# A change to a kernel

A Trainium2 kernel in raw Bass for eight cores. Each change is traced through the code before it is run; then its result is given, and at the end why.

## The inputs

From the reference program:

~~~python
D_MODEL = 1024
BATCH = 2
SEQ = 8192
DEPTH = 1
GRID_W = 64
D_MIX = D_MODEL
D_ATT = D_MIX // 2
D_HG = D_MIX - D_ATT
ATT_HEADS = 8
ATT_HEAD_DIM = D_ATT // ATT_HEADS
HG_HEADS = 4
HG_HEAD_DIM = D_HG // HG_HEADS
WIN_ROWS_MAX = 8
WIN_COLS = 16
Q_BLOCK_W = 16
K_BLOCK_W = 32
HG_CHUNK = 64
IN_WIDTHS = (D_ATT, D_ATT, D_ATT, D_ATT, D_HG, D_HG, D_HG, D_HG, D_HG)
D_IN = sum(IN_WIDTHS)
LN_EPS = 1e-5
RMS_EPS = 1e-6
DEEPNORM_ALPHA = (2.0 * DEPTH) ** 0.25
DEEPNORM_BETA = (8.0 * DEPTH) ** -0.25
def setup_inputs(seed: int = 0) -> dict:
    key = jax.random.key(seed)
    ks = jax.random.split(key, 12)
    x = jax.random.normal(ks[0], (BATCH, SEQ, D_MODEL), jnp.float32)
    col_scale = np.ones((D_IN,), np.float32)
    off = np.cumsum((0,) + IN_WIDTHS)
    col_scale[off[2]:off[3]] = DEEPNORM_BETA
    col_scale[off[7]:off[8]] = DEEPNORM_BETA
    w_in = jax.random.normal(ks[1], (DEPTH, D_MODEL, D_IN), jnp.float32) * (D_MODEL ** -0.5) * jnp.asarray(col_scale)
    b_in = 0.02 * jax.random.normal(ks[2], (DEPTH, D_IN), jnp.float32)
    rpb = 0.1 * jax.random.normal(ks[3], (DEPTH, ATT_HEADS, 2 * WIN_ROWS_MAX - 1, 2 * WIN_COLS - 1), jnp.float32)
    lb_fwd_logits = 0.5 * jax.random.normal(ks[4], (DEPTH + 1, D_HG), jnp.float32)
    lb_bwd_logits = 0.5 * jax.random.normal(ks[5], (DEPTH + 1, D_HG), jnp.float32)
    hg_norm_gain = 1.0 + 0.02 * jax.random.normal(ks[6], (DEPTH, D_HG), jnp.float32)
    w_out = jax.random.normal(ks[7], (DEPTH, D_MIX, D_MODEL), jnp.float32) * (D_MIX ** -0.5) * DEEPNORM_BETA
    b_out = 0.02 * jax.random.normal(ks[8], (DEPTH, D_MODEL), jnp.float32)
    ln_gain = 1.0 + 0.02 * jax.random.normal(ks[9], (DEPTH, D_MODEL), jnp.float32)
    ln_bias = 0.02 * jax.random.normal(ks[10], (DEPTH, D_MODEL), jnp.float32)
    return {"x": x, "w_in": w_in, "b_in": b_in, "rpb": rpb,
            "lb_fwd_logits": lb_fwd_logits, "lb_bwd_logits": lb_bwd_logits,
            "hg_norm_gain": hg_norm_gain, "w_out": w_out, "b_out": b_out,
            "ln_gain": ln_gain, "ln_bias": ln_bias}
~~~

## The kernel

This version passes the check below. Parts that the changes do not touch are left out, as marked.

~~~python
import numpy as np
from contextlib import ExitStack
import concourse.bass as bass
import concourse.mybir as mybir
from concourse.bass_utils import run_bass_kernel_spmd
F32 = mybir.dt.float32
BF16 = mybir.dt.bfloat16
U8 = mybir.dt.uint8
AF = mybir.ActivationFunctionType
ALU = mybir.AluOpType
NCORES = 8
SEQ = 8192
DM = 1024
HALO = 512
NLOC = 2048
NTOK = NLOC + 2 * HALO
NT = NTOK // 128
ALPHA = 2.0 ** 0.25
LN_EPS = 1e-5
RMS_EPS = 1e-6
NEG = -30000.0
# ... lines 22 to 28 stand in the diff
JO = (0, 3, 1, 2)
TP = (0, 1, 2, 2)
TYPES = (0, 2, 1)
TW = 896
def kt_w(kt):
    return 16 * (KT_Q[kt][1] - KT_Q[kt][0])
def unit(n):
    d, s = n // 20, n % 20
    gi, h = s // 4, s % 4
    return d, (gi if d == 0 else 5 - gi), h, gi >= 1
def loc(n):
    if n < 0:
        return 0
    return 16 * (n // 20) + max(0, n % 20 - 3)
def build_nc():
    nc = bass.Bass("TRN2", target_bir_lowering=False)
    d_xT = nc.dram_tensor("xT", [DM, NTOK], F32, kind="ExternalInput").ap()
    d_xN = nc.dram_tensor("xN", [NLOC, DM], F32, kind="ExternalInput").ap()
# ... lines 47 to 59 left out
    def A(name, shape, dtype, at=None):
        nb = int(np.prod(shape[1:])) * {F32: 4, BF16: 2, U8: 1}[dtype]
        off = pos[0] if at is None else at
        if at is None:
            pos[0] = off + (nb + 63) // 64 * 64
        assert off + nb <= SIZE, (name, off, nb)
        return nc.alloc_sbuf_tensor_at(name, list(shape), dtype, offset=abase + off)
    PS = nc.alloc_psum_tensor("ps", [128, 2, 512], F32)
    PV = [nc.alloc_psum_tensor(f"pv{i}", [128, 2, 512], F32) for i in range(2)]
    PR = [nc.alloc_psum_tensor(f"pr{i}", [128, 512], F32) for i in range(2)]
    BZ, BQ = PS[:, 0, :], PS[:, 1, :]
    BY = PV[0]
    BT, BA = PV[1][:, 0, :], PV[1][:, 1, :]
    BV, BO = PR[0][:, :], PR[1][:, :]
    def bkv(n):
        return PV[0][:, 0, :] if n < 20 else BV
    CST = A("cst", [128, NCST], F32)
    DER = A("der", [128, 44], F32)
    LBT = A("lbt", [128, 8], F32)
    IDENT = A("ident", [128, 128], BF16)
    ONESF = A("onesf", [128, 128], F32)
    M64 = A("m64", [128, 512], BF16)
    MSK = [A(f"msk{d}", [128, 128], U8) for d in range(2)]
    bvh_at = pos[0]
    BVH = A("bvh", [128, 512], F32)
    BO16 = A("bo16", [1, DM], BF16, at=bvh_at)
    ONES16 = A("ones16", [1, 128], BF16)
    OA = A("oa", [128, 4, NLOC], BF16)
    w_at = pos[0]
    W = [A(f"w{i}", [128, 8, 512], BF16) for i in range(5)]
    LNP = A("lnp", [128, 2 * DM], F32, at=w_at)
    STG = A("stg", [128, 2 * TW], F32, at=w_at + 4 * 8192)
    x_at = pos[0]
    XT = A("xt", [128, 6, 8, 512], BF16)
    ra = pos[0]
    NVX = 40 * 512 + 64
    VX = A("vx", [128, NVX], BF16)
# ... lines 97 to 109 stand in the diff
    X = [A(f"x{i}", [128, 520], F32) for i in range(2)]
    Y1 = [A(f"y{i}", [128, 512], F32) for i in range(2)]
    SIG = [A(f"sig{i}", [128, 512], F32) for i in range(2)]
    KE = [A(f"ke{i}", [128, 512], BF16) for i in range(2)]
    QE = [A(f"qe{i}", [128, 512], BF16) for i in range(2)]
    KET = [A(f"ket{i}", [128, 512], BF16) for i in range(2)]
    at_at = pos[0]
    AT = [[A(f"at{d}{i}", [128, 512], BF16) for i in range(2)] for d in range(2)]
    RS = A("rs", [128, 512], F32, at=at_at)
    S16 = [A(f"s16{i}", [128, 512], BF16) for i in range(2)]
    YR = A("yr", [128, 3, 128], F32)
    YC = A("yc", [128, 4, 128], F32)
    TOT = [[A(f"tot{d}{h}", [128, 41], F32, at=4 * C_ID + 192 * (4 * d + h)) for h in range(4)] for d in range(2)]
    PSM = [A(f"psm{i}", [128, 4], F32) for i in range(2)]
    CM = [A(f"cm{i}", [128, 4], F32) for i in range(2)]
    MV = [A(f"mv{i}", [128, 17], F32) for i in range(2)]
    VH = A("vh", [128, 20, 512], BF16)
    QS = A("qs", [128, 4, 4, 512], BF16)
    of_at = pos[0]
    OF = A("of", [128, 4, 4, 512], F32)
    OH = [A(f"oh{i}", [128, 4, 512], BF16, at=x_at + 4096 * i) for i in range(2)]
    GE = [A(f"ge{i}", [128, 512], F32, at=x_at + 5 * 8192 + 2048 * i) for i in range(2)]
    O32 = [A(f"o32{i}", [128, 512], F32, at=x_at + 5 * 8192 + 4096 + 2048 * i) for i in range(2)]
    LNB = [A(f"lnb{i}", [128, DM], F32, at=(x_at + 4 * 8192 + 4096 * i) if i < 2 else (of_at + 3 * 8192 + 4096 * (i - 2)))
           for i in range(4)]
    win = d_win.rearrange("(k p) c -> p k c", p=128)
    wout = d_wout.rearrange("(k p) c -> p k c", p=128)
    xTv = d_xT.rearrange("(k p) t -> p k t", p=128)
    def cc(i):
        return CST[:, i:i + 1]
    def dc(i):
        return DER[:, i:i + 1]
# ... lines 142 to 148 stand in the diff
             "vsc vto vsu vps vke vqe vat vst vvh vo vad vgt2 voh vr vb vag").split()
    with ExitStack() as es:
        S = {n: es.enter_context(nc.semaphore("s_" + n)) for n in names}
        block = es.enter_context(nc.Block())
        def tab_of(u):
            return 3 * (u // 4) + TP[u % 4]
        def nk_of(u):
            return 0 if u // 4 == 3 else (2 if u % 4 == 3 else 1)
        kbank, qbank, gbank = [(20 + i) % 2 for i in range(5)], [25 % 2], [26 % 2]
        at = 27
        for u in range(15):
            kbank += [(at + i) % 2 for i in range(nk_of(u))]
            at += nk_of(u) + 2
            qbank.append((at - 2) % 2)
            gbank.append((at - 1) % 2)
# ... lines 164 to 175 stand in the diff
                    ins = e.matmul(out, lhsT=lhs(k), rhs=rhs(k), start=(k == 0), stop=(k == 7))
                ins.then_inc(sig, 1)
            e.wait_ge(S["wv"], 32)
            for t in range(20):
# ... lines 180 to 186 stand in the diff
                w = lambda k: W[1][:, k, hp * 128:(hp + 1) * 128]
                if i == 0:
                    for half, (g, c0) in enumerate(((0, 256), (5, 0))):
                        for k in range(8):
                            ins = e.matmul(PR[b][:, half * 256:half * 256 + 256], lhsT=w(k), rhs=XT[:, g, k, c0:c0 + 256],
                                           start=(k == 0), stop=(k == 7))
                    ins.then_inc(S["ak"], 1)
# ... lines 194 to 210 stand in the diff
            e.wait_ge(S["wq"], 16)
            qblk(0)
            def scores(u, i):
                hp, j = u // 4, JO[u % 4]
                c = 0
                for kt in STEPS[i]:
                    q0, w = KT_Q[kt][0] * 16, kt_w(kt)
                    for hh in range(2):
                        ins = e.matmul(PS[:, hh, c:c + w],
                                       lhsT=KX[hp % 2][64 * hh:64 * hh + 64, j, kt * 128:(kt + 1) * 128],
                                       rhs=QT[u % 2][64 * hh:64 * hh + 64, q0:q0 + w], start=True, stop=True)
                    c += w
                ins.then_inc(S["sc"], 1)
            def values(u, i):
                hp, j = u // 4, JO[u % 4]
                e.wait_ge(S[("mula", "mulb", "mulc")[i]], u + 1)
                if i == 0 and u == 0:
                    e.wait_ge(S["vva"], 20)
                    e.wait_ge(S["ipool"], 1)
# ... lines 230 to 236 stand in the diff
                    last = len(STEPS[i]) - 1
                    o = (kt * 4 + j) * 512 + hp * 128
                    for nd in range(2):
                        for hh in range(2):
                            lhs = VX[:, o + 64 * hh:o + 64 * hh + 64] if nd == 0 else VX[:, 40 * 512:]
                            ins = e.matmul(PV[u % 2][64 * hh:64 * hh + 64, nd, q0:q0 + w], lhsT=lhs, rhs=P16[i][:, hh, c:c + w],
                                           start=(i == 0 and x == 0), stop=(i == 2 and x == last), skip_group_check=True,
                                           tile_position=(0, 64 * hh))
                    c += w
                ins.then_inc(S["pv"], 1)
            def first(u):
                e.wait_ge(S["qev"], u + 1)
                if u % 4 == 0:
                    e.wait_ge(S["kev"], 5 * (u // 4 + 1))
                if u > 0:
                    e.wait_ge(S["exc"], u)
                scores(u, 0)
# ... lines 254 to 256 left out
            for u in range(16):
# ... lines 258 to 260 left out
                e.wait_ge(S["exa"], u + 1)
# ... lines 262 to 265 left out
                e.wait_ge(S["exb"], u + 1)
# ... lines 267 to 273 left out
            def zblk(n):
                d, g, h, _ = unit(n)
                if n == 0:
                    e.wait_ge(S["wzf"], 16)
                    e.wait_ge(S["xg0l"], 16)
                    e.wait_ge(S["exc"], 16)
                elif n == 20:
                    e.wait_ge(S["wzb"], 16)
                if n > 0:
                    e.wait_ge(S["ae"], n)
                block8(BZ, lambda k: W[4 if d == 0 else 2][:, k, h * 128:(h + 1) * 128], lambda k: XT[:, g, k, :], S["pz"])
            def qhblk(n):
                d, g, h, _ = unit(n)
                if n == 4:
                    e.wait_ge(S["wqh"], 16)
                    e.wait_ge(S["exc"], 16)
                else:
                    e.wait_ge(S["aqv"], loc(n) - 1)
                block8(BQ, lambda k: W[1][:, k, h * 128:(h + 1) * 128], lambda k: XT[:, g, k, :], S["pq"])
            def vblk(T):
                b = 1 if T in (1, 3) else 0
                if T == 0:
                    e.wait_ge(S["wi"], 16)
# ... lines 297 to 303 stand in the diff
            def ghblk(n):
                d, g, h, _ = unit(n)
                x = loc(n) - 16
                if x == 1:
                    e.wait_ge(S["wgh"], 16)
                    e.wait_ge(S["aqv"], 16)
                else:
                    e.wait_ge(S["vgt2"], x - 1)
                block8(BQ, lambda k: W[3][:, k, h * 128:(h + 1) * 128], lambda k: XT[:, g, k, :], S["pg"])
            def omat(n):
                d, g, h, _ = unit(n)
                x = loc(n)
                e.wait_ge(S["vat"], x)
                e.wait_ge(S["gs"], 2 * x)
                if x == 1:
                    e.wait_ge(S["vvh"], 4)
                elif x <= 17:
                    e.wait_ge(S["aof"], x - 1)
                else:
                    e.wait_ge(S["vo"], x - 17)
                for m in range(4):
                    c = slice(m * 128, m * 128 + 128)
                    e.matmul(BO[:, c], lhsT=VH[:, (g % 5) * 4 + m, h * 128:(h + 1) * 128], rhs=AT[d][n % 2][:, c],
                             start=(m == 0), stop=False, skip_group_check=True)
                    ins = e.matmul(BO[:, c], lhsT=S16[n % 2][:, c], rhs=QE[n % 2][:, c], start=False, stop=(m == 3), skip_group_check=True)
                ins.then_inc(S["pO"], 1)
            def tmat(n):
# ... lines 331 to 337 stand in the diff
                    c = slice(m * 128, m * 128 + 128)
                    ins = e.matmul(BT[:, c], lhsT=KE[n % 2][:, c], rhs=IDENT[:, :], start=True, stop=True)
                ins.then_inc(S["pT"], 1)
                if not local:
                    return
                x = loc(n)
                e.wait_ge(S["vqe"], x)
                if x > 1:
                    e.wait_ge(S["vat"], x - 1)
                if x > 18:
                    e.wait_ge(S["alns"], x - 18)
                for m in range(4):
                    for hf in range(2):
                        ks = slice(m * 128 + 64 * hf, m * 128 + 64 * hf + 64)
                        c = slice(m * 128, m * 128 + 128) if hf == d else ks
                        ins = e.matmul(BA[64 * hf:64 * hf + 64, c], lhsT=KE[n % 2][:, ks], rhs=QE[n % 2][:, c], start=True, stop=True,
                                       tile_position=(0, 64 * hf))
                ins.then_inc(S["pA"], 1)
            def kvmat(n):
# ... lines 357 to 361 left out
                for m in range(4):
                    c = slice(m * 128, m * 128 + 128)
# ... lines 364 to 421 left out
        def _(e):
            e.wait_ge(S["lbs"], 1)
            e.activation(out=LBT[:, :], in_=LBT[:, :], func=AF.Exp, scale=-1.0).then_inc(S["lbe"], 1)
            def table(t, hh):
                if hh == 0:
                    e.wait_ge(S["tab"], 16 * (t + 1))
                e.activation(out=T16[t % 2][:, hh, :], in_=STG[:, hh * TW:(hh + 1) * TW], func=AF.Exp).then_inc(S["tabx"], 1)
            xw = {0: "xg0h", 1: "xg1", 3: "xg2", 5: "xg3", 7: "xg4", 9: "xg5l"}
            for t in range(20):
                kt, a = t // 2, t % 2
                g, c0 = (kt + 1) // 2, 256 * ((kt + 1) % 2)
                if a == 0:
                    if kt in xw:
                        e.wait_ge(S[xw[kt]], 16)
                    if kt >= 3:
                        e.wait_ge(S["av"], 2 * (kt - 2))
                e.activation(out=XS[kt % 3][:, :, a, :].rearrange("p k (r c) -> p k r c", c=32),
                             in_=XT[:, g, :, c0:c0 + 256].rearrange("p k (r c) -> p k r c", c=64)[:, :, :, 32 * a:32 * a + 32],
                             func=AF.Identity).then_inc(S["axs"], 1)
            table(0, 0)
            table(0, 1)
            nk = [0]
            def kevac(hp, i):
                nk[0] += 1
                e.wait_ge(S["ak"], nk[0])
                if i == 0 and hp >= 2:
                    e.wait_ge(S["sc"], 12 * (hp - 1))
                b = kbank[nk[0] - 1]
                def wins(dst, r0, src, nr):
                    for aa in range(2):
                        ins = e.activation(
                            out=dst[:, 2 * aa:2 * aa + 2, r0 * 32:(r0 + nr) * 32].rearrange("p b (r c) -> p b r c", c=32),
                            in_=bass.AP(PR[b], src + 24 * aa, [[512, 128], [8, 2], [64, nr], [1, 32]]), func=AF.Identity, bias=cc(C_KA + hp))
                    return ins
                if i == 0:
                    wins(KX[hp % 2], 0, 0, 4)
                    wins(KX[hp % 2], 36, 256, 4).then_inc(S["kev"], 1)
                else:
                    wins(KX[hp % 2], 4 + 8 * (i - 1), 0, 8).then_inc(S["kev"], 1)
            def qevac(u):
                e.wait_ge(S["aq"], u + 1)
# ... lines 463 to 476 stand in the diff
                if x >= 2:
                    e.wait_ge(S[("mula", "mulb", "mulc")[(x - 2) % 3]], (x - 2) // 3 + 1)
                w = 496 if i == 2 else 464
                e.activation(out=PX[x % 2][:, :, 0:w], in_=PS[:, :, 0:w], func=AF.Exp, scale=0.125).then_inc(S[("exa", "exb", "exc")[i]], 1)
            for i in range(5):
                kevac(0, i)
            qevac(0)
            for u in range(16):
# ... lines 485 to 496 stand in the diff
                    if u > 0:
                        e.wait_ge(S["mulc"], u)
                    table(t + 1, 0)
                pexp(u, 2)
# ... lines 501 to 507 stand in the diff
                x = X[z % 2][:, 1:513]
                e.wait_ge(S["pz"], z + 1)
                if z >= 2:
                    e.wait_ge(S["vke"], z - 1)
                e.activation(out=x, in_=BZ, func=AF.Exp, scale=-1.0, bias=dc(D_NZ + 4 * d + h)).then_inc(S["ae"], 1)
                e.wait_ge(S["ae"], z + 1)
                e.activation(out=x, in_=x, func=AF.Ln, bias=dc(D_ONE)).then_inc(S["al1"], 1)
                e.wait_ge(S["al1"], z + 1)
                e.activation(out=SIG[z % 2][:, :], in_=x, func=AF.Exp, scale=-1.0).then_inc(S["asg"], 1)
                e.wait_ge(S["asg"], z + 1)
                e.activation(out=x, in_=SIG[z % 2][:, :], func=AF.Ln, scale=dc(D_OML + 4 * d + h), bias=dc(D_LB + 4 * d + h)).then_inc(S["alf"], 1)
            def ket(n):
                e.wait_ge(S["pT"], n + 1)
                if n >= 2:
                    e.wait_ge(S["pKV"], n - 1)
                e.activation(out=KET[n % 2][:, :], in_=BT, func=AF.Identity).then_inc(S["aket"], 1)
            def decay(u):
                d, g, h, local = unit(u)
                e.wait_ge(S["vsu"], u + 1)
                e.activation(out=X[u % 2][:, 1:513], in_=Y1[u % 2][:, :], func=AF.Exp, scale=-1.0 if d == 0 else 1.0).then_inc(S["akx"], 1)
                if local:
                    e.wait_ge(S["akx"], u + 1)
                    e.activation(out=Y1[u % 2][:, :], in_=Y1[u % 2][:, :], func=AF.Exp, scale=1.0 if d == 0 else -1.0).then_inc(S["aqx"], 1)
                e.wait_ge(S["vps"], u + 1)
                if u >= 2:
                    e.wait_ge(S["vst"], 4 * (u - 1))
                    if loc(u - 2) > 0:
                        e.wait_ge(S["gs"], 2 * loc(u - 2))
                e.activation(out=CM[u % 2][:, :], in_=PSM[u % 2][:, :], func=AF.Exp).then_inc(S["acm"], 1)
            def ofevac(o):
                _, g, h, _ = unit(o)
                e.wait_ge(S["pO"], loc(o))
                e.activation(out=OF[:, g - 1, h, :], in_=BO, func=AF.Identity).then_inc(S["aof"], 1)
            def qevach(z):
# ... lines 542 to 548 stand in the diff
                e.wait_ge(S["vo"], x)
                if x > 1:
                    e.wait_ge(S["vad"], x - 1)
                else:
                    e.wait_ge(S["pO"], 16)
                e.activation(out=RS[:, :], in_=O32[o % 2][:, :], func=AF.Square).then_inc(S["asq"], 1)
            def ogate(o):
                _, g, h, _ = unit(o)
                x = loc(o) - 16
                e.wait_ge(S["pg"], x)
                if x > 2:
                    e.wait_ge(S["voh"], x - 2)
                e.activation(out=GE[o % 2][:, :], in_=BQ, func=AF.Exp, scale=-1.0, bias=dc(D_NG + h)).then_inc(S["age"], 1)
                e.wait_ge(S["age"], x)
                e.activation(out=GE[o % 2][:, :], in_=GE[o % 2][:, :], func=AF.Ln, bias=dc(D_ONE)).then_inc(S["agl"], 1)
            def meansq(o):
                x = loc(o) - 16
                e.wait_ge(S["pSS"], x)
                e.activation(out=RS[:, :], in_=BA, func=AF.Ln, scale=1.0 / 128.0, bias=dc(D_RE)).then_inc(S["alns"], 1)
            def oscale(o):
                x = loc(o) - 16
                e.wait_ge(S["vad"], x)
                e.activation(out=GE[o % 2][:, :], in_=GE[o % 2][:, :], func=AF.Exp, scale=-1.0).then_inc(S["ags"], 1)
            def moments(k):
                v = MV[k % 2]
                e.wait_ge(S["vag"], k + 1)
                e.activation(out=v[:, 14:15], in_=v[:, 13:14], func=AF.Ln, bias=dc(D_LE)).then_inc(S["alnv"], 1)
                e.activation(out=v[:, 16:17], in_=v[:, 12:13], func=AF.Identity, scale=-1.0).then_inc(S["amn"], 1)
                e.wait_ge(S["alnv"], k + 1)
                e.activation(out=v[:, 14:15], in_=v[:, 14:15], func=AF.Exp, scale=-0.5).then_inc(S["arsv"], 1)
                e.wait_ge(S["arsv"], k + 1)
                e.wait_ge(S["amn"], k + 1)
                e.activation(out=v[:, 15:16], in_=v[:, 16:17], func=AF.Identity, scale=v[:, 14:15]).then_inc(S["anm"], 1)
            def rnorm(k):
                v = MV[k % 2]
                e.wait_ge(S["anm"], k + 1)
                e.activation(out=LNB[k % 4][:, :], in_=LNB[k % 4][:, :], func=AF.Identity, scale=v[:, 14:15], bias=v[:, 15:16]).then_inc(S["arn"], 1)
# ... lines 586 to 591 stand in the diff
                    decay(u)
                if o >= 0 and unit(o)[3]:
                    ofevac(o)
                if z < 20 and unit(z)[3]:
                    qevach(z)
            for n in range(20, 46):
                z, u, o, k = n + 2, n + 1, n - 1, n - 30
                bo = 20 <= o < 40 and unit(o)[3]
                if z < 40:
                    fgate(z)
                if n < 40:
                    ket(n)
                if o == 19:
                    ofevac(o)
                if bo:
                    square(o)
                if u < 40:
# ... lines 609 to 618 left out
                    oscale(o)
        @block.vector
        def _(e):
            e.memset(ONES16[:, :], 1.0)
            e.memset(ONESF[:, :], 1.0)
            e.memset(DER[:, D_ONE:D_ONE + 1], 1.0)
            e.memset(DER[:, D_RE:D_RE + 1], RMS_EPS)
            e.memset(DER[:, D_LE:D_LE + 1], LN_EPS)
            e.memset(M64[:, :], 1.0).then_inc(S["ini"], 1)
            e.wait_ge(S["ini"], 1)
            e.memset(M64[:, :].rearrange("p (s c) -> p s c", c=64)[:, :, 0:1], 0.0).then_inc(S["ini"], 1)
            e.wait_ge(S["cst"], 16)
            for d in range(2):
                a = C_LB + 8 * d
                ins = e.tensor_tensor(out=LBT[:, 4 * d:4 * d + 4], in0=CST[:, a:a + 4], in1=CST[:, a + 4:a + 8], op=ALU.subtract)
            ins.then_inc(S["lbs"], 1)
            e.tensor_copy(out=IDENT[:, :], in_=CST[:, C_ID:C_ID + 128])
# ... lines 636 to 642 stand in the diff
            e.reciprocal(out=DER[:, D_LB:D_LB + 8], in_=LBT[:, :]).then_inc(S["lb2"], 1)
            e.wait_ge(S["lb2"], 1)
            e.tensor_scalar(out=DER[:, D_NOML:D_NOML + 8], in0=DER[:, D_LB:D_LB + 8], scalar1=-1.0, scalar2=None, op0=ALU.add)
            e.tensor_scalar(out=DER[:, D_OML:D_OML + 8], in0=DER[:, D_LB:D_LB + 8], scalar1=-1.0, scalar2=1.0, op0=ALU.mult,
                            op1=ALU.add).then_inc(S["der"], 1)
            e.wait_ge(S["bva"], 16)
            for t in range(20):
# ... lines 650 to 659 stand in the diff
                e.wait_ge(S[("exa", "exb", "exc")[i]], u + 1)
                if i == 0:
                    e.wait_ge(S["tabx"], 2 * (tab_of(u) + 1))
                if u > 0:
                    e.wait_ge(S["pv"], 3 * (u - 1) + i + 1)
                px, p = PX[x % 2], P16[i]
                sig = S[("mula", "mulb", "mulc")[i]]
                if i < 2:
                    e.tensor_tensor(out=p[:, :, 0:352].rearrange("p h (a c) -> p h a c", a=2),
                                    in0=px[:, :, 0:352].rearrange("p h (a c) -> p h a c", a=2),
                                    in1=tab[:, :, 0:176].unsqueeze(2).broadcast_to([128, 2, 2, 176]), op=ALU.mult)
                    c = 176 + 112 * i
# ... lines 672 to 708 stand in the diff
                    c = 0 if d == 0 else 40
                    ins = e.memset(TOT[d][h][:, c:c + 1], 0.0)
            for i in range(2):
                ins = e.memset(X[i][:, 0:1], 0.0)
            ins.then_inc(S["ini"], 1)
            def vevac(T):
                e.wait_ge(S["pvh"], T + 1)
                if T == 0:
                    e.wait_ge(S["bvh"], 16)
                if T == 20:
                    e.wait_ge(S["pKV"], 4)
                e.scalar_tensor_tensor(out=VH[:, T % 20, :], in0=BVH[:, :], scalar=cc(C_TM + T), in1=PR[1 if T in (1, 3) else 0][:, :],
                                       op0=ALU.mult, op1=ALU.add).then_inc(S["vvh"], 1)
            def scan(n):
                d, g, h, local = unit(n)
                x, y, tt = X[n % 2], Y1[n % 2], TOT[d][h]
                c = 8 * g if d == 0 else 8 * (g - 1)
                if n == 0:
                    e.wait_ge(S["ini"], 4)
                e.wait_ge(S["alf"], n + 1)
                if d == 0:
                    e.tensor_tensor_scan(out=y[:, :], data0=M64[:, :], data1=x[:, 1:513], initial=0.0, op0=ALU.mult, op1=ALU.add).then_inc(S["vsc"], 1)
                else:
                    e.tensor_tensor_scan(out=y[:, :], data0=x[:, 0:512], data1=M64[:, :], initial=0.0, op0=ALU.add, op1=ALU.mult).then_inc(S["vsc"], 1)
# ... lines 733 to 738 left out
                else:
                    t1 = tt[:, c:c + 8]
                    e.tensor_tensor(out=t1, in0=ends, in1=x[:, 1:513].rearrange("p (s c) -> p s c", c=64)[:, :, 63],
                                    op=ALU.add).then_inc(S["vto"], 1)
# ... lines 743 to 748 left out
                e.tensor_tensor(out=PSM[n % 2][:, :], in0=pr[:, :, 0], in1=pr[:, :, 1], op=ALU.add).then_inc(S["vps"], 1)
            def kprod(u):
# ... lines 751 to 755 left out
                e.scalar_tensor_tensor(out=KE[u % 2][:, :], in0=SIG[u % 2][:, :], scalar=1.0, in1=X[u % 2][:, 1:513],
                                       op0=ALU.subtract, op1=ALU.mult).then_inc(S["vke"], 1)
            def qprod(u):
# ... lines 759 to 765 left out
                e.scalar_tensor_tensor(out=QE[u % 2][:, :], in0=QS[:, g - 1, h, :], scalar=dc(D_NOML + 4 * d + h), in1=Y1[u % 2][:, :],
                                       op0=ALU.mult, op1=ALU.mult).then_inc(S["vqe"], 1)
# ... lines 768 to 780 left out
            def state(n):
# ... lines 782 to 786 left out
                for i in range(4):
# ... lines 788 to 798 left out
                    e.scalar_tensor_tensor(out=dst, in0=src, scalar=CM[n % 2][:, m:m + 1], in1=kv, op0=ALU.mult, op1=ALU.add).then_inc(S["vst"], 1)
            def osum(o):
# ... lines 801 to 805 left out
                e.tensor_tensor(out=O32[o % 2][:, :], in0=BO, in1=OF[:, g - 1, h, :], op=ALU.add).then_inc(S["vo"], 1)
            def addlog(o):
# ... lines 808 to 810 left out
                e.scalar_tensor_tensor(out=GE[o % 2][:, :], in0=RS[:, :], scalar=0.5, in1=GE[o % 2][:, :],
                                       op0=ALU.mult, op1=ALU.add).then_inc(S["vad"], 1)
            def ogated(o):
# ... lines 814 to 816 left out
                e.scalar_tensor_tensor(out=GE[o % 2][:, :], in0=BQ, scalar=cc(C_GH + h), in1=GE[o % 2][:, :],
                                       op0=ALU.add, op1=ALU.mult).then_inc(S["vgt2"], 1)
            def oprod(o):
# ... lines 820 to 824 left out
                e.scalar_tensor_tensor(out=OH[(4 - g) % 2][:, h, :], in0=O32[o % 2][:, :], scalar=cc(C_GAIN + h), in1=GE[o % 2][:, :],
                                       op0=ALU.mult, op1=ALU.mult).then_inc(S["voh"], 1)
            def resid(k):
# ... lines 828 to 830 left out
                e.scalar_tensor_tensor(out=b[:, :].rearrange("p (a c) -> p a c", a=2), in0=b[:, :].rearrange("p (a c) -> p a c", a=2), scalar=ALPHA,
                                       in1=BY[:, :, :], op0=ALU.mult, op1=ALU.add).then_inc(S["vr"], 1)
# ... lines 833 to 844 left out
            for n in range(-2, 20):
# ... lines 846 to 856 left out
                else:
                    vevac(2 * n + 4)
                    vevac(2 * n + 5)
                    if n == -1:
                        final(15)
# ... lines 862 to 884 left out
                if n < 40:
                    state(n)
                if bo:
                    ogated(o)
        @block.gpsimd
        def _(e):
            def loadw(slot, src, c0, sig, k0=0, k1=8):
                e.dma_start(out=W[slot][:, k0:k1, :], in_=src[:, k0:k1, c0:c0 + 512]).then_inc(S[sig], 16)
            def loadx(g, c0, c1, sig):
                e.dma_start(out=XT[:, g, :, c0:c1], in_=xTv[:, :, g * 512 + c0:g * 512 + c1]).then_inc(S[sig], 16)
            loadx(0, 256, 512, "xg0h")
            loadw(0, win, 1024, "wv", 0, 4)
            loadw(0, win, 1024, "wv", 4, 8)
            for g in range(1, 5):
                loadx(g, 0, 512, f"xg{g}")
            loadx(5, 0, 256, "xg5l")
            loadw(1, win, 512, "wk")
# ... lines 902 to 916 stand in the diff
                    e.wait_ge(S["ak"], 20)
                    loadw(1, win, 2048, "wqh")
                if u == 13:
                    e.wait_ge(S["tabx"], 24)
                    loadw(4, win, 2560, "wzf")
                if u == 14:
                    e.wait_ge(S["aq"], 16)
                    loadw(2, win, 3072, "wzb")
                    e.wait_ge(S["ag"], 16)
                    loadw(3, win, 4096, "wgh")
                if u == 15:
                    e.wait_ge(S["pv"], 48)
                    for d in range(2):
# ... lines 930 to 938 stand in the diff
                if loc(n - 2) > 0:
                    e.wait_ge(S["pO"], loc(n - 2))
                m0 = 0 if d == 0 else 3
                e.wait_ge(S["vst"], 4 * (n - 4) + 4)
                e.tensor_scalar(out=S16[n % 2][:, m0 * 128:m0 * 128 + 128], in0=YC[:, h, :], scalar1=CM[n % 2][:, m0:m0 + 1],
                                scalar2=None, op0=ALU.mult).then_inc(S["gs"], 1)
            def between(n):
                m1 = 1 - unit(n)[0]
                e.wait_ge(S["vst"], 4 * n + 3)
                e.tensor_tensor(out=S16[n % 2][:, m1 * 128:m1 * 128 + 384].rearrange("p (m c) -> p m c", m=3), in0=YR[:, :, :],
                                in1=CM[n % 2][:, m1:m1 + 3].unsqueeze(2).broadcast_to([128, 3, 128]), op=ALU.mult).then_inc(S["gs"], 1)
            for n in range(0, 46):
                k = n - 30
                local = n < 40 and unit(n)[3]
                if local:
                    carry(n)
                if 0 <= k < 16:
# ... lines 956 to 959 left out
                    e.tensor_tensor(out=b[:, :], in0=b[:, :], in1=LNP[:, 0:DM], op=ALU.mult).then_inc(S["gga"], 1)
# ... lines 961 to 970 left out
                if 0 <= k < 16:
                    e.wait_ge(S["gga"], k + 1)
                    e.tensor_tensor(out=b[:, :], in0=b[:, :], in1=LNP[:, DM:2 * DM], op=ALU.add).then_inc(S["gbi"], 1)
        @block.sync
        def _(e):
            e.dma_start(out=CST[:, :], in_=d_cst[:, :]).then_inc(S["cst"], 16)
# ... lines 977 to 979 left out
            e.wait_ge(S["tabx"], 2)
            e.dma_start(out=STG[:, :], in_=d_tab[1]).then_inc(S["tab"], 16)
            VXv = VX[:, 0:40 * 512].rearrange("p (kt j c) -> p kt j c", j=4, c=512)
            for half in range(2):
                e.wait_ge(S["vva"], 10 * (half + 1))
                ks = slice(5 * half, 5 * half + 5)
# ... lines 986 to 992 left out
            for u in range(16):
                t = tab_of(u)
                if (u == 0 or tab_of(u - 1) != t) and t + 2 < 12:
                    e.wait_ge(S["tabx"], 2 * (t + 2))
# ... lines 997 to 1047 left out
def _prep_inputs(x, w_in, b_in, rpb, lb_fwd_logits, lb_bwd_logits, hg_norm_gain, w_out, b_out, ln_gain, ln_bias):
# ... lines 1049 to 1060 left out
    for c0, v in ((C_QA, b[0:512]), (C_KA, b[512:1024]), (C_GA, b[1536:2048]), (C_QH, b[2048:2560]), (C_Z, b[2560:3072]),
# ... lines 1062 to 1069 left out
    for c in range(NCORES):
# ... lines 1071 to 1078 left out
        in_maps.append({
# ... lines 1080 to 1093 left out
~~~

## The check

Each version is built for the chip and then run in the instruction-level simulator with its race detector on. The run must end, and the outputs must be finite and agree with the reference within bounds. A version can fail by a data race, a semaphore race, a deadlock, NaN or inf, wrong values, a read of memory that it has not written, or a refusal by the build. The simulator fills memory that was never written with NaN and refuses most reads of bytes that still belong to an earlier tile. The race detector takes semaphore waits and drains, with what follows from them, as order. Queue order serves between TensorE's matmuls and transposes, except in the row-tile case below; on another engine it does not order a compute instruction's write after an earlier compute instruction's read, whatever the distance. It also counts as data races, when nothing orders them, two engines on one PSUM bank and 32-partition quadrant, reads included; two matmuls from different row tiles of one tiling mode into one bank and quadrant; and two Pool instructions in which different Q7 cores both read or both write the same 16 partitions, the cores being counted from each operand's start partition. A wait on an engine's compute instruction covers its earlier compute instructions. Most reads of SBUF or PSUM bytes last written under another tensor's name are refused, padding included.

## Change 1, to the kernel above

~~~diff
--- before.py
+++ after.py
@@ -22,7 +22,7 @@
 C_QA, C_KA, C_GA, C_QH, C_Z, C_GH, C_GAIN, C_LB, C_TM = 0, 4, 8, 12, 16, 24, 28, 32, 48
 C_ID, C_MF, C_MB = 72, 200, 328
 NCST = 456
-D_NZ, D_NG, D_HGA, D_LB, D_NOML, D_ONE, D_RE, D_LE, D_OML = 0, 8, 12, 16, 24, 32, 33, 34, 36
+D_NZ, D_NG, D_NGA, D_LB, D_NOML, D_ONE, D_RE, D_LE, D_OML = 0, 8, 12, 16, 24, 32, 33, 34, 36
 KT_Q = {0: (0, 4), 1: (0, 8), 2: (0, 12), 3: (5, 16), 4: (9, 20), 5: (13, 24), 6: (17, 28), 7: (21, 32), 8: (25, 32), 9: (29, 32)}
 STEPS = ((3, 4, 8), (5, 6, 0, 9), (1, 2, 7))
 KC0 = (0, 8, 24, 32)
@@ -97,13 +97,14 @@
     KX = [A(f"kx{i}", [128, 4, 1280], BF16) for i in range(2)]
     QT = [A(f"qt{i}", [128, 512], BF16) for i in range(2)]
     tg_at = pos[0] + 4096
-    TG = [A(f"tg{i}", [128, 512], F32) for i in range(3)]
+    EG = [A(f"eg{i}", [128, 512], F32) for i in range(2)]
+    HG = [A("hg0", [128, 512], F32)]
     T16 = [A(f"t16{i}", [128, 2, TW], BF16) for i in range(2)]
     vt_at = pos[0]
     PX = [A(f"px{i}", [128, 2, 496], F32) for i in range(2)]
     P16 = [A(f"p16{i}", [128, 2, 496], BF16) for i in range(3)]
     RB = [A(f"rb{i}", [128, 512], F32) for i in range(2)]
-    HG = A("hg", [128, 512], F32)
+    HG.append(A("hg1", [128, 512], F32))
     XS = [A(f"xs{i}", [128, 8, 2, 128], BF16, at=vt_at + 4096 * i) for i in range(3)]
     BVA = A("bva", [128, 512], F32, at=tg_at)
     pos[0] = ra
@@ -142,7 +143,7 @@
     names = ("cst bva bvh bout lnp wv wk wq wg wi wqh wzf wzb wgh wo0 wo1 xg0h xg0l xg5l xg5h xg1 xg2 xg3 xg4 "
              "tab vx1 vx2 xn0 xn1 xn2 xn3 so0 so1 so2 so3 "
              "ini ipool der lbe lbs lb1 lb2 "
-             "axs av ak aq ag sc pv kev qev tnh agh exa exb exc tabx vva vgt mula mulb mulc rec fin gpr "
+             "axs av ak aq ag sc pv kev qev aeg vhg exa exb exc tabx vva mula mulb mulc vden vnum aln arc fin "
              "pz pq pvh pg pT pA pKV pO pSS pY "
              "ae al1 alf asg aqv aket akx aqx acm aof asq alns age agl ags alnv arsv amn anm arn "
              "gs gga gbi "
@@ -164,12 +165,12 @@
         @block.tensor
         def _(e):
             nb = [0]
-            rel = [None, None]
+            rel = [(), ()]
             def ring():
                 b = nb[0] % 2
                 nb[0] += 1
-                if rel[b] is not None:
-                    e.wait_ge(*rel[b])
+                for w in rel[b]:
+                    e.wait_ge(*w)
                 return b
             def block8(out, lhs, rhs, sig):
                 for k in range(8):
@@ -180,7 +181,7 @@
                 e.wait_ge(S["axs"], t + 1)
                 b = ring()
                 block8(PR[b][:, :], lambda k: XS[t // 2 % 3][:, k, t % 2, :], lambda k: W[0][:, k, :], S["av"])
-                rel[b] = (S["vva"], t + 1)
+                rel[b] = ((S["vva"], t + 1),)
             nk = [0]
             def kblk(hp, i):
                 b = ring()
@@ -194,17 +195,17 @@
                 else:
                     block8(PR[b][:, :], w, lambda k: XT[:, i, k, :], S["ak"])
                 nk[0] += 1
-                rel[b] = (S["kev"], nk[0])
+                rel[b] = ((S["kev"], nk[0]),)
             def cols(k, j):
                 return XT[:, 1:5, k, :].rearrange("p g (r c) -> p g r c", c=64)[:, :, :, j * 16:(j + 1) * 16]
             def qblk(u):
                 b = ring()
                 block8(PR[b][:, :], lambda k: W[2][:, k, (u // 4) * 128:(u // 4) * 128 + 128], lambda k: cols(k, JO[u % 4]), S["aq"])
-                rel[b] = (S["qev"], u + 1)
+                rel[b] = ((S["qev"], u + 1),)
             def gblk(u):
                 b = ring()
                 block8(PR[b][:, :], lambda k: W[3][:, k, (u // 4) * 128:(u // 4) * 128 + 128], lambda k: cols(k, JO[u % 4]), S["ag"])
-                rel[b] = (S["agh"], u + 1)
+                rel[b] = ((S["aeg"], u + 1), (S["vhg"], u + 1))
             e.wait_ge(S["wk"], 16)
             for i in range(5):
                 kblk(0, i)
@@ -230,7 +231,8 @@
                 if i == 0 and u in (2, 3):
                     e.wait_ge(S["vx1" if u == 2 else "vx2"], 16 * 16)
                 if i == 0 and u >= 2:
-                    e.wait_ge(S["fin"], u - 1)
+                    e.wait_ge(S["vden"], u - 1)
+                    e.wait_ge(S["vnum"], u - 1)
                 c = 0
                 for x, kt in enumerate(STEPS[i]):
                     q0, w = KT_Q[kt][0] * 16, kt_w(kt)
@@ -297,7 +299,8 @@
                 elif T == 20:
                     e.wait_ge(S["xg5h"], 16)
                 if T < 2:
-                    e.wait_ge(*rel[b])
+                    for w in rel[b]:
+                        e.wait_ge(*w)
                 else:
                     e.wait_ge(S["vvh"], T if T > 4 else T - 1)
                 block8(PR[b][:, :], lambda k: XT[:, T // 4, k, (T % 4) * 128:(T % 4) * 128 + 128], lambda k: W[0][:, k, :], S["pvh"])
@@ -331,7 +334,8 @@
                 d, g, h, local = unit(n)
                 e.wait_ge(S["vke"], n + 1)
                 if n == 0:
-                    e.wait_ge(S["fin"], 16)
+                    e.wait_ge(S["vden"], 16)
+                    e.wait_ge(S["vnum"], 16)
                 else:
                     e.wait_ge(S["aket"], n)
                 for m in range(4):
@@ -463,14 +467,16 @@
                 if u >= 2:
                     e.wait_ge(S["sc"], 3 * (u - 1))
                 e.activation(out=QT[u % 2][:, :], in_=PR[qbank[u]][:, :], func=AF.Identity, bias=cc(C_QA + u // 4)).then_inc(S["qev"], 1)
-            def tanh(u):
+            def egate(u):
                 e.wait_ge(S["ag"], u + 1)
-                if u >= 3:
-                    e.wait_ge(S["gpr"], u - 2)
-                e.activation(out=TG[u % 3][:, :], in_=PR[gbank[u]][:, :], func=AF.Tanh, scale=0.5, bias=dc(D_HGA + u // 4)).then_inc(S["tnh"], 1)
-                if u > 0:
-                    e.wait_ge(S["vgt"], u)
-                e.activation(out=HG[:, :], in_=PR[gbank[u]][:, :], func=AF.Identity, scale=0.5, bias=dc(D_HGA + u // 4)).then_inc(S["agh"], 1)
+                if u >= 2:
+                    e.wait_ge(S["vden"], u - 1)
+                e.activation(out=EG[u % 2][:, :], in_=PR[gbank[u]][:, :], func=AF.Exp, scale=-1.0, bias=dc(D_NGA + u // 4)).then_inc(S["aeg"], 1)
+            def invert(u):
+                e.wait_ge(S["vden"], u + 1)
+                e.activation(out=RB[u % 2][:, :], in_=RB[u % 2][:, :], func=AF.Ln).then_inc(S["aln"], 1)
+                e.wait_ge(S["aln"], u + 1)
+                e.activation(out=RB[u % 2][:, :], in_=RB[u % 2][:, :], func=AF.Exp, scale=-1.0).then_inc(S["arc"], 1)
             def pexp(u, i):
                 x = 3 * u + i
                 e.wait_ge(S["sc"], x + 1)
@@ -485,12 +491,14 @@
                 hp, j = u // 4, u % 4
                 pexp(u, 0)
                 if u == 0:
-                    tanh(0)
+                    egate(0)
                 for i in range(nk_of(u)):
                     kevac(hp + 1, j + i)
                 pexp(u, 1)
                 if u < 15:
                     qevac(u + 1)
+                if u > 0:
+                    invert(u - 1)
                 t = tab_of(u)
                 new = (u == 0 or tab_of(u - 1) != t) and t + 1 < 12
                 if new:
@@ -501,7 +509,7 @@
                 if new:
                     table(t + 1, 1)
                 if u < 15:
-                    tanh(u + 1)
+                    egate(u + 1)
             e.wait_ge(S["der"], 1)
             def fgate(z):
                 d, g, h, local = unit(z)
@@ -542,7 +550,7 @@
                 _, g, h, _ = unit(z)
                 e.wait_ge(S["pq"], loc(z))
                 if z == 4:
-                    e.wait_ge(S["gpr"], 16)
+                    e.wait_ge(S["fin"], 16)
                 e.activation(out=QS[:, g - 1, h, :], in_=BQ, func=AF.Identity, bias=cc(C_QH + h)).then_inc(S["aqv"], 1)
             def square(o):
                 x = loc(o) - 16
@@ -586,6 +594,8 @@
             for n in range(-2, 20):
                 z, u, o = n + 2, n + 1, n - 1
                 fgate(z)
+                if z == 0:
+                    invert(15)
                 if n >= 0:
                     ket(n)
                 if u >= 0:
@@ -636,7 +646,7 @@
             e.tensor_copy(out=MSK[0][:, :], in_=CST[:, C_MF:C_MF + 128])
             e.tensor_copy(out=MSK[1][:, :], in_=CST[:, C_MB:C_MB + 128])
             e.tensor_scalar(out=DER[:, D_NZ:D_NZ + 12], in0=CST[:, C_Z:C_Z + 12], scalar1=-1.0, scalar2=None, op0=ALU.mult)
-            e.tensor_scalar(out=DER[:, D_HGA:D_HGA + 4], in0=CST[:, C_GA:C_GA + 4], scalar1=0.5, scalar2=None, op0=ALU.mult).then_inc(S["ini"], 1)
+            e.tensor_scalar(out=DER[:, D_NGA:D_NGA + 4], in0=CST[:, C_GA:C_GA + 4], scalar1=-1.0, scalar2=None, op0=ALU.mult).then_inc(S["ini"], 1)
             e.wait_ge(S["lbe"], 1)
             e.tensor_scalar(out=LBT[:, :], in0=LBT[:, :], scalar1=1.0, scalar2=None, op0=ALU.add).then_inc(S["lb1"], 1)
             e.wait_ge(S["lb1"], 1)
@@ -650,10 +660,14 @@
                 e.wait_ge(S["av"], t + 1)
                 c = (t // 2 * 4 + 3 * (t % 2)) * 512
                 e.tensor_tensor(out=VX[:, c:c + 512], in0=PR[t % 2][:, :], in1=BVA[:, :], op=ALU.add).then_inc(S["vva"], 1)
-            def gate(u):
-                e.wait_ge(S["agh"], u + 1)
-                e.scalar_tensor_tensor(out=TG[u % 3][:, :], in0=TG[u % 3][:, :], scalar=1.0, in1=HG[:, :],
-                                       op0=ALU.add, op1=ALU.mult).then_inc(S["vgt"], 1)
+            def gcopy(u):
+                e.wait_ge(S["ag"], u + 1)
+                if u == 0:
+                    e.wait_ge(S["vva"], 20)
+                if u >= 2:
+                    e.wait_ge(S["fin"], u - 1)
+                e.tensor_scalar(out=HG[u % 2][:, :], in0=PR[gbank[u]][:, :], scalar1=cc(C_GA + u // 4), scalar2=None,
+                                op0=ALU.add).then_inc(S["vhg"], 1)
             def mult(u, i):
                 x = 3 * u + i
                 tab = T16[tab_of(u) % 2]
@@ -672,37 +686,38 @@
                     e.tensor_tensor(out=p[:, :, 352:464], in0=px[:, :, 352:464], in1=tab[:, :, c:c + 112], op=ALU.mult).then_inc(sig, 1)
                 else:
                     e.tensor_tensor(out=p[:, :, 0:496], in0=px[:, :, 0:496], in1=tab[:, :, 400:896], op=ALU.mult).then_inc(sig, 1)
-            def recip(u, q):
-                if q == 0:
-                    e.wait_ge(S["pv"], 3 * (u + 1))
-                    if u >= 2:
-                        e.wait_ge(S["fin"], u - 1)
-                c = slice(256 * q, 256 * q + 256)
-                e.reciprocal(out=RB[u % 2][:, c], in_=PV[u % 2][:, 1, c]).then_inc(S["rec"], 1)
+            def denom(u):
+                e.wait_ge(S["pv"], 3 * (u + 1))
+                e.wait_ge(S["aeg"], u + 1)
+                if u >= 2:
+                    e.wait_ge(S["fin"], u - 1)
+                e.scalar_tensor_tensor(out=RB[u % 2][:, :], in0=EG[u % 2][:, :], scalar=1.0, in1=PV[u % 2][:, 1, :],
+                                       op0=ALU.add, op1=ALU.mult).then_inc(S["vden"], 1)
+            def numer(u):
+                e.wait_ge(S["vhg"], u + 1)
+                e.tensor_tensor(out=HG[u % 2][:, :], in0=PV[u % 2][:, 0, :], in1=HG[u % 2][:, :], op=ALU.mult).then_inc(S["vnum"], 1)
             def final(u):
                 hp, j = u // 4, JO[u % 4]
-                e.wait_ge(S["gpr"], u + 1)
-                e.wait_ge(S["pv"], 3 * (u + 1))
+                e.wait_ge(S["arc"], u + 1)
+                e.wait_ge(S["vnum"], u + 1)
                 e.tensor_tensor(out=OA[:, hp, :].rearrange("p (r c) -> p r c", c=64)[:, :, 16 * j:16 * j + 16],
-                                in0=PV[u % 2][:, 0, :].rearrange("p (r c) -> p r c", c=16),
+                                in0=HG[u % 2][:, :].rearrange("p (r c) -> p r c", c=16),
                                 in1=RB[u % 2][:, :].rearrange("p (r c) -> p r c", c=16), op=ALU.mult).then_inc(S["fin"], 1)
             for u in range(16):
                 mult(u, 0)
                 if u == 0:
-                    gate(0)
-                if u >= 2:
-                    final(u - 2)
+                    gcopy(0)
                 if u >= 1:
-                    recip(u - 1, 0)
+                    denom(u - 1)
+                    numer(u - 1)
                 mult(u, 1)
+                mult(u, 2)
                 if u >= 1:
-                    recip(u - 1, 1)
-                mult(u, 2)
+                    final(u - 1)
                 if u < 15:
-                    gate(u + 1)
-            final(14)
-            recip(15, 0)
-            recip(15, 1)
+                    gcopy(u + 1)
+            denom(15)
+            numer(15)
             e.wait_ge(S["pv"], 48)
             for d in range(2):
                 for h in range(4):
@@ -902,15 +917,13 @@
             loadw(2, win, 0, "wq")
             loadw(3, win, 1536, "wg")
             e.memset(VX[:, 40 * 512:], 1.0).then_inc(S["ipool"], 1)
-            def grr(u):
-                e.wait_ge(S["rec"], 2 * (u + 1))
-                e.wait_ge(S["vgt"], u + 1)
-                e.tensor_tensor(out=RB[u % 2][:, :], in0=TG[u % 3][:, :], in1=RB[u % 2][:, :], op=ALU.mult).then_inc(S["gpr"], 1)
             for u in range(16):
                 if u == 1:
+                    e.wait_ge(S["pv"], 3)
                     loadx(0, 0, 256, "xg0l")
                     loadx(5, 256, 512, "xg5h")
                 if u == 2:
+                    e.wait_ge(S["pv"], 6)
                     e.wait_ge(S["av"], 20)
                     loadw(0, win, 3584, "wi")
                 if u == 11:
@@ -930,9 +943,6 @@
                         for i in range(2):
                             ins = e.memset(AT[d][i][:, :], 0.0)
                     ins.then_inc(S["ipool"], 1)
-                if u < 15:
-                    grr(u)
-            grr(15)
             def carry(n):
                 d, g, h, _ = unit(n)
                 e.wait_ge(S["acm"], n + 1)
~~~

### Trace

1. The hunks, in order.
- Line 25: `D_HGA` becomes `D_NGA`, DER columns 12–15.
- Allocation: `TG` (three) and `HG` become `EG[0..1]`, `HG[0]`, and `HG[1]` in the old `hg` place.
- Names: `tnh agh vgt rec gpr` go; `aeg vhg vden vnum aln arc` arrive.
- PE ring: `rel[b]` becomes a tuple of waits; a g block is released by `aeg` and `vhg`.
- PE `values`, `vblk`, `tmat`: waits on `vden`/`vnum` replace `fin`; `vblk` loops over `rel`.
- ACT: `tanh` becomes `egate` (one read of `PR[gbank[u]]`) plus `invert` on `RB`; `qevach` waits `fin` 16; `invert(15)` follows `fgate(0)`.
- DVE: DER scaling becomes −1; `gate`, `recip` become `gcopy`, `denom`, `numer`; `final` reads `HG` and `RB`.
- Pool: `grr` is removed; waits on `pv` 3 and 6 are added.

2. Space. Offsets from `ra`: VX 41088 bytes, KX to 61568, QT to 63616. `EG` takes 63616 and 65664, `HG[0]` 67712, T16 69760–76928, PX to 84864, P16 to 90816, RB 90816 and 92864, `HG[1]` 94912–96960. Four 2048-byte slots replace four, so nothing grows. This closes on equal totals.

3. Does an alias harm `HG[0]`? `tg_at` is 63616 + 4096 = 67712, so `BVA` lies under `HG[0]`. `gcopy(0)` writes `HG[0]` after `if u == 0: e.wait_ge(S["vva"], 20)`, and the twenty `vva` adds are the readers of BVA. The write covers all 512 columns before `numer(0)` reads them under the new name. XS spans 12288 bytes from 76928, up to 89216, which stops below RB. That alias is closed.

4. Do later buffers land on live bytes? QS runs 49280–65664 (over EG0), OF 65664–98432 (over EG1, HG, RB). ACT waits `fin` 16 in `qevach` at z = 4. `final(15)` waits `arc` 16 and follows `denom(15)` and `numer(15)` on DVE, so every reader is covered by that wait, as are ACT's own RB reads. `ofevac` comes later on ACT. VH (28800–49280) touches only VX and KX, and DVE waits `pv` 48 first. Ordered.

5. DER constants: columns 12–15 hold −b, written by DVE before its `vva` adds. PE's ring waits on `vva`, and ACT's waits on `ak` and `ag` follow that, so `egate(0)` reads written bytes. The arithmetic: `EG` = exp(−(g+b)), `RB` = (1+EG)·den, inverted by Ln then Exp(−1), `HG` = g+b times the numerator. The product is silu(g)·num/den, equal to the old (tanh+1)·half form.

6. Legality: `denom` has in0 in SBUF and in1 in PSUM, `numer` the reverse. The Trainium skill's PSUM page allows a VectorE instruction at most one tensor input from PSUM, and each has one. Outputs are fp32 in SBUF. Legal.

7. Who reads the g bank? PE's `gblk(u)` writes `PR[b]` and signals `ag`. The old `tanh` held both reads, Tanh and Identity, on ACT. Now ACT runs `e.wait_ge(S["ag"], u + 1)` then `activation(out=EG[u % 2]..., in_=PR[gbank[u]][:, :]...)`, while DVE runs `e.wait_ge(S["ag"], u + 1)` then `tensor_scalar(out=HG[u % 2]..., in0=PR[gbank[u]][:, :]...)`. Both take all 128 partitions and all 512 columns of the same bank. Is there an edge between them?

8. Trip u = 0, `gbank[0]` = 26 % 2 = 0, so `PR[0]`. DVE reaches `gcopy(0)` after `mult(0,0)`, which waited `exa` 1 and `tabx` 2. ACT signals `exa` 1 in `pexp(0,0)`, and `egate(0)` is issued after it. So DVE's knowledge of ACT ends before `egate(0)`. `egate(0)` has only `ag` ≥ 1 and no `vden` wait. `gcopy(0)` has `ag` ≥ 1 and `vva` ≥ 20. Neither waits `aeg` 1 or `vhg` 1. Both become free from the same `ag` increment: unordered.

9. Trip u = 1: DVE's `gcopy(1)` follows `mult(0,2)`, which waited `exc` 1; ACT's `egate(1)` follows `pexp(0,2)`, the signaller, and a table. Again no edge. Middle trip u = 8: `egate(8)` waits `vden` 7, i.e. `denom(6)`. `gcopy(8)` waits `fin` 7, i.e. `final(6)`, and follows `final(6)` in DVE's iteration 7; that stands on `arc` 7, raised by `invert(6)` in ACT's iteration 7, before `egate(8)`. Last trip u = 15: `egate(15)` waits `vden` 14 and `gcopy(15)` `fin` 14, both about earlier units.

10. Could the ring's waits order the pair? The tuple `((S["aeg"], u + 1), (S["vhg"], u + 1))` makes the next PE writer of that bank wait for both readers; it orders PE after them, not one reader against the other. `denom(u)` waits `aeg` u+1, but it is issued after `gcopy(u)`. So the question closes against the change: ACT and DVE read one bank and the same four quadrants with no order. The Trainium skill's PSUM page says that ACT read with DVE read on one bank × quadrant raises `PSUM_COLLISION`, and that colliding readers mostly get wrong data.

11. Other waits, deadlock in particular. `invert(u-1)` in ACT's iteration u needs `vden` u, which needs `pv` 3u and `aeg` u, the latter from ACT's earlier trip. `mult(u,2)` needs `pexp(u,2)`, issued after `invert(u-1)`; `denom(u-1)` is ahead of it on DVE. `values(u,0)` waits `vden` and `vnum` u−1, raised in DVE's iteration u−1. No cycle shows; PE's loop body, lines 258–273, is left out. RB reuse: `denom(u)` waits `fin` u−1. EG reuse: `egate(u)` waits `vden` u−1. `HG` reuse: `gcopy(u)` waits `fin` u−1. Each is covered.

12. Pool: with `grr` gone, `pv` 3 and 6 replace the order that came through `rec`; the XT loads keep their order after unit 0 and 1's values.

13. Weighing. The single fault is the pair of unordered reads of `PR[gbank[u]]` by ACT and DVE, from unit 0 onward. It is a missing edge on every schedule and arises before any output is compared. The forecast is a data race, reported as two engines on one PSUM bank.

Verdict before the run: it fails with a data race (chance of passing: 4 in 100).

### Result

The version failed with a data race.

~~~text
PsumBankConflict: PSUM bank conflict (core 0): DVE READ(pr0) and the earlier Activation READ(pr0) both use PSUM bank 6, partitions 0-31, and nothing orders them: the earlier instruction is Activation instruction #38 and engine DVE is only synchronized with Activation instructions through #37.
Prior Instruction I-4469 : ACT Activation out=[dt.float32@eg0_68_set:[[512, 128], [1, 512]]] in=[dt.float32@pr0_set:[[512, 128], [1, 512]], dt.float32@der_44_set+12:[[44, 128], [1, 1]], -1, 0] func=ActivationFunctionType.Exp  update:S[s_aeg]++1
Current Instruction I-6118 : DVE TensorScalarPtr out=[dt.float32@hg0_70_set:[[512, 128], [1, 512]]] in=[dt.float32@pr0_set:[[512, 128], [1, 512]], dt.float32@cst_43_set+8:[[456, 128], [1, 1]]] op0=AluOpType.add reverse0=False op1=AluOpType.bypass reverse1=False apply_transpose=False is_tensor_scalar_addr=False is_scalar_tensor_tensor=False is_tensor_tensor_scan=False negate_second_output=False  update:S[s_vhg]++1
~~~

## Trying a fix

Steps 7 and 8 found it: Activation #38 is `egate(0)` reading `pr0`, DVE's read is `gcopy(0)`, and DVE knows Activation only through #37. A repair can order the two readers for every unit; `gcopy(u)` waiting for `aeg` u+1 does so.

~~~diff
--- before.py
+++ after.py
@@ -662,5 +662,5 @@
                 e.tensor_tensor(out=VX[:, c:c + 512], in0=PR[t % 2][:, :], in1=BVA[:, :], op=ALU.add).then_inc(S["vva"], 1)
             def gcopy(u):
-                e.wait_ge(S["ag"], u + 1)
+                e.wait_ge(S["aeg"], u + 1)
                 if u == 0:
                     e.wait_ge(S["vva"], 20)
~~~

`egate(u)` waits for `ag` u+1 before it raises `aeg`, so the new wait also orders DVE after PE's write. The added risk is deadlock: `egate(u)` needs `vden` u−1, raised by `denom(u - 2)`, which DVE issues before `gcopy(u)`. For unit 0 it needs only `ag` and earlier ACT work. No count or space changes. A second fault in the left-out loop bodies is the remaining risk. Chance of passing: 90 in 100.

The patched version passed the check.

The run confirms the cause: with `gcopy(u)` behind `aeg` u + 1, no data race and no deadlock is reported; the patched version was not run on a chip. The patch cures the fault and adds one edge for each unit, with no more order than two readers of one bank need. It gives up the freedom of the two reads to overlap. The move of the gate arithmetic to `EG`, `HG` and `RB` stays whole.

## Why change 1 failed

The deciding rule is that two engines on one PSUM bank and quadrant need an order between them, reads included; it stands in the check's terms and on the Trainium skill's PSUM page. Before the change both reads of the gate bank were on ACT, so no second engine read it. That page reports wrong data from colliding reads, so on a chip these two could return wrong data if they overlapped (not run).

The trace in hindsight. The forecast was right, and steps 7 and 8 decided it.

Step 12 is false in its last clause: both XT loads stand behind `pv` 3, unit 0's values, while the wait on `pv` 6 guards the weight load `loadw(0, win, 3584, "wi")`. This does not bear on the fault. Step 11 left PE's loop body open; the patched version's pass settles in the simulator the doubts on deadlock, aliases and reuse.

To carry over. When a change leaves two engines accessing one PSUM bank and 32-partition quadrant, reads included, check for an order between the two accesses, by a direct wait or by what follows from other waits; waits of both on the producer, or of the next writer on both, do not supply it.
